# A change to a kernel

A Trainium2 kernel in raw Bass. Each change is traced through the code before it is run; then its result is given, and at the end why.

## The inputs

From the reference program:

~~~python
D_MODEL = 1024
BATCH = 1
SEQ = 256
DEPTH = 1
DEC_BATCH = 8
DEC_SEQ = 4
PAST_LEN = 2048
PAGE_SIZE = 128
DN_HEADS = 4
DN_DK = 128
DN_DV = 128
DN_KEY = DN_HEADS * DN_DK
DN_VAL = DN_HEADS * DN_DV
DN_CONV = 4
DN_CONV_DIM = 2 * DN_KEY + DN_VAL
DN_CHUNK = 64
SSM_INNER = D_MODEL
SSM_HEADDIM = 64
SSM_HEADS = SSM_INNER // SSM_HEADDIM
SSM_GROUPS = 2
SSM_STATE = 128
SSM_CONV = 4
SSM_CONV_DIM = SSM_INNER + 2 * SSM_GROUPS * SSM_STATE
SSM_CHUNK = 64
MOE_GROUPS = 4
MOE_PER_GROUP = 8
MOE_EXPERTS = MOE_GROUPS * MOE_PER_GROUP
MOE_TOPK = 2
MOE_FF = D_MODEL // 4
EPS = 1e-6
IN_SIZES = (DN_CONV_DIM, DN_VAL, DN_HEADS, DN_HEADS,
            SSM_CONV_DIM, SSM_INNER, SSM_HEADS,
            D_MODEL, D_MODEL)
D_IN_PROJ = sum(IN_SIZES)
kernel_name = 'hybrid_gdn_ssd_hmoe_adaln_step'
~~~

The reference program's inputs, by name, type and shape:

~~~text
x_prompt: float32 [1, 256, 1024]
x_sample: float32 [8, 4, 1024]
c_prompt: float32 [1, 1024]
c_sample: float32 [8, 1024]
state_dn_conv: float32 [1, 8, 3, 1536]
state_dn_rec: float32 [1, 8, 4, 128, 128]
state_ssm_conv: float32 [1, 8, 3, 1536]
state_ssm_rec: float32 [1, 8, 16, 64, 128]
w_ada: float32 [1, 1024, 6144]
b_ada: float32 [1, 6144]
norm_mix_w: float32 [1, 1024]
w_in: float32 [1, 1024, 6680]
dn_conv_w: float32 [1, 4, 1536]
dn_A_log: float32 [1, 4]
dn_dt_bias: float32 [1, 4]
dn_norm_w: float32 [1, 128]
w_dn_out: float32 [1, 512, 1024]
ssm_conv_w: float32 [1, 4, 1536]
ssm_conv_b: float32 [1, 1536]
ssm_A_log: float32 [1, 16]
ssm_dt_bias: float32 [1, 16]
ssm_D: float32 [1, 16]
ssm_norm_w: float32 [1, 1024]
w_ssm_out: float32 [1, 1024, 1024]
w_out: float32 [1, 1024, 1024]
norm_ffn_w: float32 [1, 1024]
w_group_router: float32 [1, 1024, 4]
b_group_router: float32 [1, 4]
w_expert_router: float32 [1, 1024, 32]
b_expert_router: float32 [1, 32]
w_exp_gate: float32 [1, 32, 1024, 256]
w_exp_up: float32 [1, 32, 1024, 256]
w_exp_down: float32 [1, 32, 256, 1024]
w_ada_final: float32 [1024, 2048]
b_ada_final: float32 [2048]
final_norm_w: float32 [1024]
~~~

## The kernel

This version passes the check below. Parts that the changes do not touch are left out, as marked.

~~~python
from contextlib import ExitStack
import concourse.bass as bass
from concourse import mybir
F32 = mybir.dt.float32
I32 = mybir.dt.int32
ALU = mybir.AluOpType
ACT = mybir.ActivationFunctionType
AX = mybir.AxisListType
P = 128
D = 1024
KT = D // P
SEQ = 256
NB, NT = 8, 4
SMP = NB * NT
TOK = SEQ + SMP
# ... lines 16 to 18 left out
NC = 1 + NB
CPAD = 32
DH = 4
SH = 16
HD = 64
NG = DH + SH
QKV = 1536
NQ = QKV // P
NU = 2 * NQ
# ... lines 28 to 32 left out
ADA_N = 512
# ... lines 34 to 41 left out
ST = SLOTS // P
ESLOT = 4
ETURN = 2 * ESLOT
EXW = 3 * D * FF // P
# ... lines 46 to 54 left out
def hybrid_step(nc, T, O):
    ctx = ExitStack()
    with ctx:
        def sb(name, shape, dt=F32):
            return ctx.enter_context(nc.sbuf_tensor(name, shape, dt))
        sems = {}
        def S(name):
            if name not in sems:
                sems[name] = ctx.enter_context(nc.semaphore(name))
            return sems[name]
        ident = sb("ident", [P, P])
        ones = sb("ones", [P, P])
        tri = sb("tri", [P, P])
        neg = sb("neg", [P, P])
        tri_s = sb("tri_s", [SMP, SMP])
# ... lines 70 to 75 stand in the diff
        xT = sb("xT", [P, KT, TOK])
        modT = sb("modT", [P, 64, NC])
        colA = sb("colA", [P, A_ROWS])
        colB = sb("colB", [P, B_ROWS])
        scl = sb("scl", [P, KT, NC])
        gsm = sb("gsm", [P, 3, 24])
# ... lines 82 to 84 left out
        wsm = sb("wsm", [P, KT, 24])
        c_new = sb("c_new", [P, NU, 27])
        MIX = 28970
        NA = MIX + (NU + ZT) * TOK
        arena = sb("arena", [P, NA])
        def carve(at, *shape, parts=P):
            n = 1
            for d in shape:
                n *= d
            assert at + n <= NA, (at, shape)
            ap = arena[0:parts, at:at + n]
            if len(shape) == 2:
                ap = ap.rearrange("p (a b) -> p a b", b=shape[1])
            if len(shape) == 3:
                ap = ap.rearrange("p (a b c) -> p a b c", b=shape[1], c=shape[2])
            return ap, at + n
        CO, at = carve(MIX, NU, TOK)
        ZC, at = carve(at, ZT, TOK)
        at = 0
        ada_ring, w_ring = [], []
        for _ in range(2):
            v, at = carve(at, KT, ADA_N)
            ada_ring.append(v)
        for _ in range(2):
            v, at = carve(at, KT, WN)
            w_ring.append(v)
        cst, _ = carve(KT * ADA_N, NU, P, parts=27)
        U, at = carve(at, NU, ROW)
        cv_at = at
        cv, at = carve(at, NQ, CROW)
        dn_halo, q = carve(cv_at, QKV, parts=NB * HALO)
        ssm_halo, q = carve(q, QKV, parts=NB * HALO)
        tabA, q = carve(q, P, parts=A_ROWS)
        tabB, q = carve(q, P, parts=B_ROWS)
        c_tok, _ = carve(at, D, parts=NC)
        HN, at = carve(at, KT, TOK)
        sq, _ = carve(at, KT, TOK)
        x_tok, at = carve(at, 3, D)
# ... lines 123 to 128 stand in the diff
        YI, _ = carve(at, 2, 512)
        EB, at = carve(at, 8, P)
        Qd, at = carve(at, DH, P)
        CBd, _ = carve(at, 8, P)
        Lt, at = carve(at, DH, P)
        Mk, at = carve(at, DH, P)
        CE, _ = carve(at, 8, P)
        CE_s, _ = carve(at, NB, SMP)
        Y, at = carve(at, DH, P)
        Yt, at = carve(at, DH, P)
        Wt, at = carve(at, DH, P)
        kTok, at = carve(at, DH, P)
        vTok, at = carve(at, DH, P)
        Yt_c, Y_c, Mk_c, L_c = (m[:, :, c:c + HF] for m in (Yt, Mk) for c in (0, HF))
        R, at = carve(at, DH, P)
        xdt, at = carve(at, 8, HD)
        xw, at = carve(at, 8, HD)
# ... lines 146 to 156 stand in the diff
        Km, at = carve(at, NB, DH, SMP)
        q = at - NB * DH * SMP - 2 * DH * P - 2 * NB * P - P
        CBd2, q = carve(q, 8, P)
        CE2, q = carve(q, 8, P)
        Rs, _ = carve(at - NB * DH * SMP, DH, P)
        o_s, _ = carve(at - NB * DH * SMP, DH, SMP)
        Sd, at = carve(at, DH, P)
        hT, at = carve(at, SH, HD)
        w_dn, at = carve(0, DH, D)
        w_so, at = carve(at, KT, D)
        w_o, at = carve(at + 2 * 8 * P, KT, D)
        merged, at = carve(at, KT, TOK)
        mtmp, at = carve(at, 2, TOK)
        assert at <= MIX
        at = 0
# ... lines 172 to 177 left out
        H2, at = carve(at, KT, TOK)
        XsT, at = carve(2 * EXW, KT, SLOTS)
        ys_at = at
        YsT, at = carve(at, KT, SLOTS)
        tok_at = at
        h2_tok, at = carve(at, 3, D)
        Pm, at = carve(at, 3, SLOTS)
        iota, at = carve(at, SLOTS)
# ... lines 186 to 201 left out
        Ys, _ = carve(2 * EXW, ST, D)
# ... lines 203 to 207 left out
        y_fin, _ = carve(ys_at, KT, TOK)
        o_tok, _ = carve(0, 3, D)
# ... lines 210 to 215 left out
        bias_row = sb("bias_row", [P, NG])
        alog_row = sb("alog_row", [P, NG])
        dcol = sb("dcol", [SH, NC])
        sp = sb("sp", [P, 3, NG])
        t1 = sb("t1", [P, 3, NG])
        t2 = sb("t2", [P, 3, NG])
        G = sb("G", [P, 3, NG])
        csum = sb("csum", [P, 3, NG])
        ecs = sb("ecs", [P, 3, NG])
        dte = sb("dte", [P, 3, NG])
# ... lines 226 to 231 left out
        ps = ctx.enter_context(nc.psum_tensor("ps", [P, 8, 512], F32))
        def heads(i, n, cols, parts=P, width=P):
            k = -(-n * width // 512)
            v = ps[0:parts, i:i + k, :].rearrange("p a (h c) -> p (a h) c", c=width)
            return v[:, 0:n, 0:cols]
# ... lines 237 to 299 left out
        def tail_pe(e):
            mm, tr = nc.tensor.matmul, nc.tensor.transpose
# ... lines 302 to 380 left out
            with e.Fori(0, E // ETURN) as i:
                bounds = [e.value_load(tab[0:1, 0, bass.ds(i * ETURN, 1)], min_val=0, max_val=5 * E - 1)]
                for s in range(ETURN):
# ... lines 384 to 387 left out
                    with e.Fori(bounds[s], bounds[s + 1]) as c:
# ... lines 389 to 396 left out
                        tr(ps[:, 1, 0:P], h_row[:], ident[:, :]).then_inc(S("h_mm"), 1)
# ... lines 398 to 441 left out
        def tail_act(e, inverse_root, prompt_modulated):
# ... lines 443 to 450 left out
            for t, (o, p) in enumerate(TILES):
                for half in range(2):
                    e.wait_ge(S("h2t_mm"), 2 * t + half + 1)
                    act(h2_tok[0:p, t, half * 512:(half + 1) * 512], ps[0:p, 2 + 2 * t + half if t < 2 else 6 + half, :],
                        ACT.Copy).then_inc(S("h2_tok"), 1)
# ... lines 456 to 458 left out
            for k in range(KT):
                e.wait_ge(S("xs_mm"), k + 1)
                b = 4 + 2 * (k % 2)
                act(XsT[:, k, 0:PAIRS], ps[:, b:b + 2, :].rearrange("p a n -> p (a n)")[:, 0:PAIRS], ACT.Copy).then_inc(S("xs"), 1)
# ... lines 463 to 466 left out
            def result_copied(n):
                e.wait_ge(S("yrow_mm"), n + 1)
                e.wait_ge(S("ys_w"), n + 1)
                act(y_col.rearrange("p m n -> p (m n)"), ps[:, 3, :], ACT.Copy).then_inc(S("y_col"), 1)
            with e.Fori(0, E // ETURN) as i:
                first = e.value_load(tab[0:1, 0, bass.ds(i * ETURN, 1)], min_val=0, max_val=5 * E - 1)
                for s in range(ETURN):
                    end, slot = expert_end(e, i, s)
                    with e.Fori(first, end) as c:
                        off = window(e, c, first, slot)
                        e.wait_ge(S("gu_mm"), c + 1)
                        act(xwin, XsT[:, :, bass.ds(off, CW)], ACT.Copy).then_inc(S("xwin"), 1)
# ... lines 479 to 482 left out
                        act(hact[:].rearrange("p f n -> p (f n)"), ps[:, 1, 0:P], ACT.Copy).then_inc(S("hact"), 1)
# ... lines 484 to 487 left out
            for s in range(ST):
                w = min(P, PAIRS - s * P)
                for half in range(2):
                    i = 2 * s + half
                    e.wait_ge(S("ys_mm"), i + 1)
                    act(Ys[0:w, s, half * 512:(half + 1) * 512], ps[0:w, 4 + i % 4, :], ACT.Copy).then_inc(S("ys"), 1)
# ... lines 494 to 499 left out
            for t, (o, p) in enumerate(TILES):
                for half in range(2):
                    i = 2 * t + half
                    e.wait_ge(S("ot_mm"), i + 1)
                    act(o_tok[0:p, t, half * 512:(half + 1) * 512], ps[0:p, 2 + i, :], ACT.Copy).then_inc(S("o_tok"), 1)
        def tail_dve(e, link, norm_scale, modulated, samples_modulated):
            v = nc.vector
            tt, ts, stt = v.tensor_tensor, v.tensor_scalar, v.scalar_tensor_tensor
            for m in range(KT):
# ... lines 509 to 514 left out
                tt(merged[:, m, :], mtmp[:, 0, :], mtmp[:, 1, :], ALU.add).then_inc(S("merged"), 1)
            def gated_add(m, src, gate, sem):
# ... lines 517 to 522 left out
                tt(xT[:, m, SEQ:TOK], xT[:, m, SEQ:TOK], mtmp[:, 0, 0:SMP], ALU.add).then_inc(S(sem), 1)
# ... lines 524 to 618 left out
        def _(e):
            def load(dst, src, s):
                e.dma_start(dst, src).then_inc(S(s), 16)
            stores = [0]
            def store(dst, src):
                e.dma_start(dst, src).then_inc(S("stored"), 16)
# ... lines 625 to 678 left out
            for h in range(DH):
                load(Sin[:, h], T["state_dn_rec"][0, :, h].rearrange("b k v -> k b v"), "sin_ld")
            hs_in = T["state_ssm_rec"][0].rearrange("b h p n -> (h p) b n")
            hs_out = O["ssm_rec_s"][0].rearrange("b h p n -> (h p) b n")
            e.wait_ge(S("cstate"), NU // 4)
            for name, c0 in (("dn_conv", 0), ("ssm_conv", NQ)):
                store(O[name + "_p"][0, 0], cst[0:3, c0:c0 + NQ, :].rearrange("p a b -> p (a b)"))
                store(O[name + "_s"][0].rearrange("b t c -> (b t) c"),
# ... lines 687 to 705 stand in the diff
            store(O["dn_rec_p"][0, 0].rearrange("h k v -> k h v"), Sd)
            e.wait_ge(S("ht_out"), 2)
            store(O["ssm_rec_p"][0, 0].rearrange("(j a) p n -> (a p) j n", a=2), hT_out)
            tail_loads(e, load, store)
            e.wait_ge(S("stored"), 16 * stores[0])
        @block.gpsimd
        def _(e):
            n = [0]
            def link(ins):
                n[0] += 1
                ins.then_inc(S("pool_chain"), 1)
                e.wait_ge(S("pool_chain"), n[0])
            g = nc.gpsimd
            tail_pool_early(e, link)
            def select(ap, pattern, base, mult, op=ALU.is_ge, fill=0.0):
                link(g.affine_select(out=ap, in_=ap, pattern=pattern, base=base, channel_multiplier=mult,
                                     compare_op=op, fill=fill))
# ... lines 723 to 730 left out
            select(tri[:], [[1, P]], 0, -1)
            link(g.memset(neg[:], 0.0))
            select(neg[:], [[1, P]], 0, -1, fill=NEG)
            for m, start, fill in ((tri_s, 1.0, 0.0), (neg_s, 0.0, NEG)):
                link(g.memset(m[:], start))
                select(m[:], [[1, SMP]], 0, -1, fill=fill)
                select(m[:].rearrange("p (b t) -> p b t", t=NT), [[-NT, NB], [0, NT]], 0, 1, fill=fill)
            link(g.memset(same_s[:], 1.0))
            select(same_s[:].rearrange("p (b t) -> p b t", t=NT), [[-NT, NB], [0, NT]], 0, 1)
            select(same_s[:].rearrange("p (b t) -> p b t", t=NT), [[NT, NB], [0, NT]], NT - 1, -1)
# ... lines 741 to 746 stand in the diff
                odd = level[:, l, :].rearrange("p (n c s) -> p n c s", c=2, s=s)[:, :, 1, :]
                link(g.memset(odd, 1.0))
                select(odd, [[-2 * s, P // (2 * s)], [0, s]], 0, 1)
                select(odd, [[2 * s, P // (2 * s)], [0, s]], s - 1, -1)
# ... lines 751 to 753 left out
            g.affine_select(out=hv, in_=hv, pattern=[[-2, KT], [-1, 2], [0, HD]], base=0, channel_multiplier=1,
# ... lines 755 to 757 left out
            for b in range(NB):
                c0 = SROW + b * STEP + NT
# ... lines 760 to 765 left out
            for b in range(NB):
                c0 = SEQ + b * NT
                link(g.tensor_copy(out=Km[:, b, :, b * NT:(b + 1) * NT], in_=CO[:, DH:2 * DH, c0:c0 + NT]))
# ... lines 769 to 794 stand in the diff
                l = tr(ps[:, 1, k * NC:(k + 1) * NC], c_tok[:, k * P:(k + 1) * P], ident[0:NC, 0:NC])
            l.then_inc(S("first_mm"), 1)
            e.wait_ge(S("tab_ld"), 16 * 10)
            tr(ps[:, 0, 0:A_ROWS], tabA, ident[0:A_ROWS, 0:A_ROWS])
            tr(ps[:, 0, 128:128 + B_ROWS], tabB, ident[0:B_ROWS, 0:B_ROWS]).then_inc(S("first_mm"), 1)
# ... lines 800 to 805 left out
            def ada_transposed(slot, bank):
                tr(ps[:, bank, P:2 * P], mod_rows[:, slot, :], ident[:, :]).then_inc(S("mod_mm"), 1)
# ... lines 808 to 831 left out
            for i, halo in enumerate((dn_halo, ssm_halo)):
                for m in range(NQ):
                    l = tr(ps[:, 2 + i, m * 24:(m + 1) * 24], halo[:, m * P:(m + 1) * P], ident[0:24, 0:24])
                l.then_inc(S("halo_mm"), 1)
            e.wait_ge(S("hn"), 1)
            e.wait_ge(S("x_mod"), KT)
# ... lines 838 to 844 stand in the diff
            def project(i, first):
                for sl in range(2):
# ... lines 847 to 849 left out
                    for m in range(2):
                        for k in range(KT):
                            l = mm(ps[:, 2 + 2 * sl + m, 0:TOK], w_ring[sl][:, k, m * P:(m + 1) * P], HN[:, k, :],
# ... lines 853 to 865 left out
            for m in range(2 * DH):
                if m >= 2:
                    e.wait_ge(S("qk_ln"), m - 1)
                mm(ps[:, m % 2, 0:TOK], ones[:, :], sq[:, m, :], start=True, stop=True).then_inc(S("qk_mm"), 1)
            e.wait_ge(S("consts"), 2)
# ... lines 871 to 879 stand in the diff
            for j in range(KT):
                l = mm(ps[:, 7, 16 + j * NC:16 + (j + 1) * NC], head_rows[:, j, :], dcol[:], start=True, stop=True)
# ... lines 882 to 900 left out
            def ssd_front(n, t, g):
                (o, p), (bc, bb, cb, cs, bx, by, bh, bm) = TILES[t], (SSD_S if t == 2 else SSD_P)[0]
                U_ = tri if p == P else tri_s
                B_, C_ = CO[:, 20 + g, o:o + p], CO[:, 22 + g, o:o + p]
                for h in range(8):
                    l = mm(heads(cs, 8, p)[:, h], G[0:p, t, DH + 8 * g + h:DH + 8 * g + h + 1].broadcast_to([p, P]), U_[0:p, 0:p],
# ... lines 907 to 917 stand in the diff
                    for b in range(NB):
# ... lines 919 to 925 stand in the diff
                e.wait_ge(S("s_ready"), 2 * n + g + 1)
                if t == 2:
                    e.wait_ge(S("hst"), 8 * (g + 1))
                for j in range(4):
                    for a in range(2):
                        h = 2 * j + a
                        out = heads(by, 4, p)[HD * a:HD * (a + 1), j]
                        l = mm(out, xdt[0:p, h, :], CBd_[0:p, h, 0:p], start=True, stop=(t != 1))
                        if t == 1:
                            l = mm(out, hT[:, 8 * g + h, :], CE_[:, h, :], start=False, stop=True)
                if t == 2:
# ... lines 937 to 941 left out
                    for c in range(2):
                        for j in range(4):
                            l = tr(ps[:, 6 + c, j * P:(j + 1) * P], YI[:, c, j * P:(j + 1) * P], ident[:, :])
                l.then_inc(S("y_mm"), 1)
                if t != 2:
                    mm(ps[:, bh, :], Bt[0:p, :], xw[0:p, :, :].rearrange("p a b -> p (a b)"), start=True, stop=True).then_inc(S("dh_mm"), 1)
                else:
                    e.wait_ge(S("bm"), g + 1)
                    for j in range(4):
                        if j == 2:
# ... lines 952 to 960 stand in the diff
                e.wait_ge(S("o_sq"), n + 1)
                mm(heads(bank, DH, p), ones[:, :], sqm[:, :, 0:p], start=True, stop=True).then_inc(S("o_ms"), 1)
            def ssd_squares(n, t, g):
                p, bm = TILES[t][1], (SSD_S if t == 2 else SSD_P)[0][7][g]
                e.wait_ge(S("y_sq"), 2 * n + g + 1)
                for j in range(4):
                    l = mm(ps[:, bm, 0:p], ones[:, :], sqm[:, j, 0:p], start=(j == 0), stop=(j == 3))
                l.then_inc(S("y_ms"), 1)
            lv, mk = [0], [0]
            for n, t in enumerate(ORDER):
# ... lines 971 to 977 left out
                for h in range(DH):
                    l = mm(heads(0, DH, p)[:, h], G[0:p, t, h:h + 1].broadcast_to([p, P]), U_[0:p, 0:p], start=True, stop=True)
                l.then_inc(S("dn_sums"), 1)
                for h in range(DH):
                    mm(heads(1, DH, p)[:, h], beta[0:p, t, h:h + 1].broadcast_to([p, P]), ident[0:p, 0:p], start=True, stop=True)
                for h in range(DH):
                    k_, q_ = CO[:, DH + h, o:o + p], CO[:, h, o:o + p]
# ... lines 985 to 991 stand in the diff
                    e.wait_ge(S("km"), 1)
                    e.wait_ge(S("sin_ld"), 64)
                    for h in range(DH):
                        for b in range(NB):
                            l = mm(heads(6, DH, P, p)[:, h], Km[:, b, h, :], Sin[:, h, b, :], start=(b == 0), stop=(b == NB - 1))
# ... lines 997 to 1019 left out
                else:
# ... lines 1021 to 1056 left out
                    l.then_inc(S("wy_mm"), 1)
                    ssd_y(n, t, 1)
                    e.wait_ge(S("y_up"), lv[0] + 1)
# ... lines 1060 to 1066 stand in the diff
                bo, bs, bm = DN_S if t == 2 else DN_P
                e.wait_ge(S("vnew"), n + 1)
                for h in range(DH):
                    out = heads(bo, DH, p)[:, h]
                    l = mm(out, vnew[0:p, h, :], Qd[0:p, h, 0:p], start=True, stop=(t != 1))
                    if t == 1:
                        l = mm(out, Sd[:, h, :], qe[:, h, :], start=False, stop=True)
                if t == 2:
# ... lines 1075 to 1080 left out
                    for c in range(2):
                        for h in range(DH):
                            l = tr(ps[:, 6 + c, h * P:(h + 1) * P], YI[:, c, h * P:(h + 1) * P], ident[:, :])
                l.then_inc(S("o_mm"), 1)
                if t != 2:
                    for h in range(DH):
                        l = mm(heads(bs, DH, P)[:, h], kd[0:p, h, :], vnew[0:p, h, :], start=True, stop=True)
                    l.then_inc(S("ds_mm"), 1)
                else:
                    for h in range(DH):
# ... lines 1091 to 1099 stand in the diff
                if t != 2:
                    o_squares(n, t, bm)
                if t == 2:
                    for g in range(2):
                        e.wait_ge(S("o_out"), n + 1)
                        if g:
                            e.wait_ge(S("y_out"), 1)
                            e.wait_ge(S("hs_new"), 4)
                        else:
                            e.wait_ge(S("sin_new"), DH)
# ... lines 1110 to 1120 left out
        def _(e):
            act = nc.scalar.activation
            n_ = [0]
            def link(ins):
                n_[0] += 1
                ins.then_inc(S("act_chain"), 1)
                e.wait_ge(S("act_chain"), n_[0])
            e.wait_ge(S("c_ld"), 32)
            act(c_tok, c_tok, ACT.Silu).then_inc(S("c_silu"), 1)
            for k in range(KT):
                e.wait_ge(S("x_mm"), k + 1)
                act(xT[:, k, :], ps[:, k % 4 + 2, 0:TOK], ACT.Copy).then_inc(S("xT"), 1)
# ... lines 1133 to 1152 left out
            def evac(i, kind, blk=True):
                for m in range(4):
                    if m == 2 and blk:
                        e.wait_ge(S("ada_mm"), i + 4)
                        act(mod_rows[:, 0, :], ps[:, 6, 0:P], ACT.Copy).then_inc(S("mod_row"), 1)
                    e.wait_ge(S("proj_mm"), i * 4 + (m + 1))
                    src = ps[:, 2 + m, 0:TOK]
                    if kind[0] == "u":
# ... lines 1161 to 1163 left out
                        act(dst[:, SROW:ROW].rearrange("p (b t) -> p b t", t=STEP)[:, :, HALO:STEP],
                            src[:, SEQ:TOK].rearrange("p (b t) -> p b t", t=NT), ACT.Copy).then_inc(S("proj_read"), 1)
# ... lines 1166 to 1168 left out
            def mod_evac(i):
                e.wait_ge(S("mod_mm"), i + 4)
                act(modT[:, bass.ds(i * 4 + 12, 4), :], ps[:, 6, P:2 * P].rearrange("p (m c) -> p m c", c=CPAD)[:, :, 0:NC],
                    ACT.Copy).then_inc(S("mod_read"), 1)
# ... lines 1173 to 1194 left out
            e.wait_ge(S("co"), NQ)
            act(sq, CO[:, 0:2 * DH, :], ACT.Square).then_inc(S("qk_sq"), 1)
# ... lines 1197 to 1210 left out
            act(EL2[:].rearrange("p a b -> p (a b)"), ps[:, 1, 0:NG * NB], ACT.Exp).then_inc(S("sums"), 1)
# ... lines 1212 to 1215 left out
            for i in range(NU // 4):
                e.wait_ge(S("cstate_mm"), i + 1)
                act(cst[:, 4 * i:4 * i + 4, :].rearrange("p a b -> p (a b)"), ps[0:27, i % 2, :], ACT.Copy).then_inc(S("cstate"), 1)
# ... lines 1219 to 1226 left out
            def ssd_decays(n, t, g):
# ... lines 1228 to 1230 left out
                if t == 2:
                    for b in range(NB):
                        e.wait_ge(S("hst_mm"), 8 * g + b + 1)
                        act(HsT[:, b, :], ps[:, 5 + b % 2, :], ACT.Copy).then_inc(S("hst"), 1)
                    e.wait_ge(S("inter_mm"), g + 2)
                    act(YI, ps[:, 6:8, :], ACT.Copy).then_inc(S("inter"), 1)
# ... lines 1237 to 1246 left out
            for n, t in enumerate(ORDER):
# ... lines 1248 to 1256 left out
                if t == 2:
                    act(Yt[0:p, :, 0:p], heads(0, DH, p, p), ACT.Copy).then_inc(S("yt"), 1)
                    e.wait_ge(S("w_mm"), 1)
                    act(Wt[0:p, :, 0:p], heads(1, DH, p, p), ACT.Copy).then_inc(S("w"), 1)
                    lv += 1
                else:
                    act(Yt_c, heads(0, DH, HF, P, HF), ACT.Copy).then_inc(S("yt"), 1)
                    for l in range(1, 7):
                        e.wait_ge(S("w_mm"), lv + 1)
                        r = slice(0 if l < 6 else HF, P)
                        act(Wt[r, :, 0:HF], ps[r, 1, 0:DH * HF].rearrange("p (h c) -> p h c", c=HF), ACT.Copy).then_inc(S("w"), 1)
# ... lines 1268 to 1274 left out
                            ssd_norm(n, t, 0)
                            ssd_bounds(n, t, 1)
# ... lines 1277 to 1283 stand in the diff
                bo, bs, bm = DN_S if t == 2 else DN_P
                if t == 2:
                    e.wait_ge(S("inter_mm"), 1)
                    act(YI, ps[:, 6:8, :], ACT.Copy).then_inc(S("inter"), 1)
# ... lines 1288 to 1302 left out
            for i in range(2):
                e.wait_ge(S("ht_mm"), i + 1)
                act(hT_out[:, 4 * i:4 * i + 4, :].rearrange("p a b -> p (a b)"), ps[:, 2 + i, :], ACT.Copy).then_inc(S("ht_out"), 1)
            tail_act(e, inverse_root, prompt_modulated)
        @block.vector
        def _(e):
            v = nc.vector
            tt, ts, stt = v.tensor_tensor, v.tensor_scalar, v.scalar_tensor_tensor
            n_ = [0]
            def link(ins):
                n_[0] += 1
                ins.then_inc(S("dve_chain"), 1)
                e.wait_ge(S("dve_chain"), n_[0])
# ... lines 1316 to 1348 left out
            modulated(HN)
            samples_modulated(HN, SHIFT1, 1)
            e.nop().then_inc(S("hn"), 1)
            for i in range(2):
                e.wait_ge(S("halo_mm"), i + 1)
                for b in range(NB):
                    l = v.tensor_copy(U[:, NQ * i:NQ * (i + 1), SROW + b * STEP:SROW + b * STEP + HALO],
                                      ps[:, 2 + i, 0:NQ * 24].rearrange("p (m r) -> p m r", r=24)[:, :, 3 * b:3 * b + 3])
                l.then_inc(S("halo_read"), 1)
# ... lines 1358 to 1365 stand in the diff
            tt(t1[:], t1[:], a, ALU.max).then_inc(S("gsm_arg"), 1)
            e.wait_ge(S("gsm_f"), 1)
            link(ts(t2[:], t1[:], 1.0, None, ALU.add))
            link(ts(sp[:], t2[:], -1.0, 1e-30, ALU.add, ALU.add))
            link(v.reciprocal(sp[:], sp[:]))
            link(tt(sp[:], sp[:], t1[:], ALU.mult))
# ... lines 1372 to 1383 left out
            tt(GM[:], G[0:SMP, 2, :].unsqueeze(2).broadcast_to([SMP, NG, NB]),
               seq_of[:].unsqueeze(1).broadcast_to([SMP, NG, NB]), ALU.mult).then_inc(S("gates"), 1)
            for first, conv in ((0, colA[:, A_CONV:A_CONV + 48]), (NQ, colB[:, B_CONV:B_CONV + 48])):
                for m in range(NQ):
# ... lines 1388 to 1393 left out
                    for i in range(1, 4):
                        l = stt(acc, u[:, i:i + CROW], conv[:, NQ * i + m:NQ * i + m + 1], acc, ALU.mult, ALU.add)
# ... lines 1396 to 1399 left out
            stt(CO[:, 0:DH, :], sq[:, 0:DH, :], P ** -0.5, CO[:, 0:DH, :], ALU.mult, ALU.mult)
            link(tt(CO[:, DH:2 * DH, :], sq[:, DH:2 * DH, :], CO[:, DH:2 * DH, :], ALU.mult))
            e.nop().then_inc(S("qk_normed"), 1)
            e.wait_ge(S("sums_mm"), 1)
# ... lines 1404 to 1413 stand in the diff
            link(v.tensor_copy(drep[:].rearrange("p a b -> p (a b)"), ps[:, 7, 16:16 + KT * NC]))
            e.nop().then_inc(S("drep"), 1)
# ... lines 1416 to 1421 left out
            def ssd_front(n, t, g):
                p, (bc, bb, cb, cs, bx, by, bh, bm) = TILES[t][1], (SSD_S if t == 2 else SSD_P)[0]
                ng = neg if p == P else neg_s
                hs = slice(DH + 8 * g, DH + 8 * g + 8)
# ... lines 1426 to 1428 left out
                for h in range(8):
                    c = DH + 8 * g + h
# ... lines 1431 to 1439 stand in the diff
                l = tt(CBd_[0:p, :, 0:p], D2[0:p, :, 0:p], ps[0:p, bc:bc + 1, 0:p].broadcast_to([p, 8, p]), ALU.mult)
                if t == 1:
                    l = tt(CE_[:, :, 0:p], EB[:, :, 0:p], CO[:, 22 + g:23 + g, o:o + p].broadcast_to([P, 8, p]), ALU.mult)
                if t == 2:
                    l = tt(CE_s.rearrange("p b (h t) -> p h b t", t=NT), EB[:, :, 0:p].rearrange("p h (b t) -> p h b t", t=NT),
                           CO[:, 22 + g, o:o + p].rearrange("p (b t) -> p b t", t=NT).unsqueeze(1).broadcast_to([P, 8, NB, NT]),
                           ALU.mult)
                l.then_inc(S("s_ready"), 1)
            def ssd_y(n, t, g):
                (o, p), ((bc, bb, cb, cs, bx, by, bh, bm), (CBd_, CE_, R_)) = TILES[t], SSD_S if t == 2 else SSD_P
                hs = slice(DH + 8 * g, DH + 8 * g + 8)
# ... lines 1451 to 1455 left out
                if t == 2:
                    for a in range(2):
                        half = slice(HD * a, HD * (a + 1))
                        for j in range(4):
                            r = R_[half, j, 0:p].rearrange("p (c b t) -> p c b t", c=2, t=NT)
                            inter = ps[half, 6:8, j * P:(j + 1) * P].rearrange("p c (b h t) -> p c b h t", h=8, t=NT)
                            l = tt(r, r, inter[:, :, :, 2 * j + a, :], ALU.add)
                    link(l)
                tt(R_[:, :, 0:p], R_[:, :, 0:p], ZC[:, 4 + 4 * g:8 + 4 * g, o:o + p], ALU.mult).then_inc(S("y1"), 1)
                if t == 2:
# ... lines 1466 to 1472 stand in the diff
                    dh = heads(bh, 8, HD, P, HD)
                    if t == 0:
                        v.tensor_copy(hg, dh).then_inc(S("ht"), 1)
                    else:
                        link(tt(hg, hg, elast[:, t, hs].unsqueeze(2).broadcast_to([P, 8, HD]), ALU.mult))
                        tt(hg, hg, dh, ALU.add).then_inc(S("ht"), 1)
            def ssd_out(n, t, g):
                (o, p), R_ = TILES[t], (SSD_S if t == 2 else SSD_P)[1][2]
                e.wait_ge(S("y_root"), 2 * n + g + 1)
                for j in range(4):
                    c = B_SNORM + 4 * g + j
                    l = stt(CO[:, NQ + 4 * g + j, o:o + p], R_[:, j, 0:p], colB[:, c:c + 1], rs[:, 0, 0:p], ALU.mult, ALU.mult)
                l.then_inc(S("y_out"), 1)
            lv = [0]
            for n, t in enumerate(ORDER):
                o, p = TILES[t]
                ng = neg if p == P else neg_s
                e.wait_ge(S("dn_eb"), n + 1)
                for h in range(DH):
# ... lines 1492 to 1501 stand in the diff
                tt(Qd[0:p, :, 0:p], heads(3, DH, p, p), dec, ALU.mult)
                lo, hi = slice(0, HF), slice(HF, P)
                if t == 2:
                    def lev(l):
                        return level[0:p, l:l + 1, 0:p].broadcast_to([p, DH, p])
                    link(tt(Lt[0:p, :, 0:p], heads(1, DH, p, p), Lt[0:p, :, 0:p], ALU.mult))
                    link(tt(Y[0:p, :, 0:p], Lt[0:p, :, 0:p], lev(0), ALU.mult))
                    tt(Mk[0:p, :, 0:p], Lt[0:p, :, 0:p], lev(1), ALU.mult).then_inc(S("mk"), 1)
                    link(tt(Y[0:p, :, 0:p], ident[0:p, 0:p].unsqueeze(1).broadcast_to([p, DH, p]), Y[0:p, :, 0:p], ALU.subtract))
# ... lines 1511 to 1537 left out
                for l_ in range(1, 7 if t != 2 else 2):
# ... lines 1539 to 1545 left out
                    if t == 2:
                        tt(Y[0:p, :, 0:p], Y[0:p, :, 0:p], heads(2, DH, p, p), ALU.subtract).then_inc(S("y_up"), 1)
# ... lines 1548 to 1552 left out
                    else:
                        ts(Y[lo, :, hi], heads(2, DH, HF, P, HF)[lo], -1.0, None, ALU.mult).then_inc(S("y_up"), 1)
# ... lines 1555 to 1571 left out
                if t == 2:
                    e.wait_ge(S("inter_mm"), 1)
                    for h in range(DH):
                        tt(Sin[:, h], Sin[:, h], EL2[:, h, :].unsqueeze(2).broadcast_to([P, NB, P]), ALU.mult)
                    e.wait_ge(S("o_mm"), 1)
                    link(v.tensor_copy(out=o_s, in_=heads(bo, DH, SMP)))
                    for b in range(NB):
                        at_ = slice(b * NT, (b + 1) * NT)
                        inter = ps[:, 6 + b // 4, :].rearrange("p (h b t) -> p h b t", h=DH, b=4)[:, :, b % 4, at_]
                        l = tt(o_s[:, :, at_], o_s[:, :, at_], inter, ALU.add)
                    link(l)
# ... lines 1583 to 1589 stand in the diff
                    if t == 0:
                        l = v.tensor_copy(Sd, heads(bs, DH, P))
                    else:
                        for h in range(DH):
                            l = stt(Sd[:, h, :], Sd[:, h, :], elast[:, t, h:h + 1], heads(bs, DH, P)[:, h], ALU.mult, ALU.add)
                    l.then_inc(S("sd_new"), 1)
                e.wait_ge(S("o_root"), n + 1)
                on = CO[:, 0:DH, o:o + p]
# ... lines 1598 to 1630 left out
~~~

## The check

Each version is built for the chip and then run in the instruction-level simulator with its race detector on. The run must end, and the outputs must be finite and agree with the reference within bounds. A version can fail by a data race, a semaphore race, a deadlock, NaN or inf, wrong values, a read of memory that it has not written, or a refusal by the build. The simulator fills memory that was never written with NaN and refuses most reads of bytes that still belong to an earlier tile.

## Change 1, to the kernel above

~~~diff
--- before.py
+++ after.py
@@ -70,6 +70,8 @@
         neg_s = sb("neg_s", [SMP, SMP])
         same_s = sb("same_s", [SMP, SMP])
         seq_of = sb("seq_of", [SMP, NB])
+        quad = sb("quad", [P, 4, 2])
+        pair = sb("pair", [P, 2])
         level = sb("level", [P, 7, P])
         head_rows = sb("head_rows", [SH, KT, P])
         eps_c = sb("eps_c", [P, 1])
@@ -123,6 +125,7 @@
         at = 0
         Sin, at = carve(at, DH, NB, P)
         Hs, at = carve(at, 4, NB, P)
+        Hs_g = (Hs, carve(0, 4, NB, P)[0])
         HsT, at = carve(at, NB, 4 * P)
         hT_out, _ = carve(at, KT, P)
         D2, at = carve(at, 8, P)
@@ -146,11 +149,9 @@
         vnew, at = carve(at, DH, P)
         kd, at = carve(at, DH, P)
         qe, at = carve(at, DH, P)
-        Bm, _ = carve(at, NB, P, parts=SMP)
-        Vm = []
-        for _ in range(2):
-            v, at = carve(at, NB, P, parts=SMP)
-            Vm.append(v)
+        Vm, at = carve(at, DH, 2, P)
+        Bm, _ = carve(at, 2, P)
+        at += NB * P
         Bt, at = carve(at, P)
         rs, at = carve(at, DH, P)
         sqm, at = carve(at, DH, P)
@@ -687,19 +688,19 @@
                       cst[3:27, c0:c0 + NQ, :].rearrange("p a b -> p (a b)"))
             e.wait_ge(S("stored"), 64)
             for j in range(4):
-                load(Hs[:, j], hs_in[j * P:(j + 1) * P], "hs_ld")
+                load(Hs_g[0][:, j], hs_in[j * P:(j + 1) * P], "hs_ld")
             for h in range(DH):
                 e.wait_ge(S("sin_new"), h + 1)
                 store(O["dn_rec_s"][0, :, h].rearrange("b k v -> k b v"), Sin[:, h])
+            e.wait_ge(S("stored"), 16 * stores[0])
+            e.wait_ge(S("hs_ld"), 64)
+            for j in range(4):
+                load(Hs_g[1][:, j], hs_in[(4 + j) * P:(5 + j) * P], "hs_ld")
             for g in range(2):
                 for j in range(4):
                     e.wait_ge(S("hs_new"), 4 * g + j + 1)
-                    e.dma_start(hs_out[(4 * g + j) * P:(4 * g + j + 1) * P], Hs[:, j]).then_inc(S("hs_stored"), 16)
-                e.wait_ge(S("hs_stored"), 64 * (g + 1))
-                if g == 0:
-                    for j in range(4):
-                        load(Hs[:, j], hs_in[(4 + j) * P:(5 + j) * P], "hs_ld")
-            e.wait_ge(S("stored"), 16 * stores[0])
+                    e.dma_start(hs_out[(4 * g + j) * P:(4 * g + j + 1) * P], Hs_g[g][:, j]).then_inc(S("hs_stored"), 16)
+            e.wait_ge(S("hs_stored"), 128)
             load(w_dn, T["w_dn_out"][0].rearrange("(k p) n -> p k n", p=P), "wout_ld")
             load(w_so, T["w_ssm_out"][0].rearrange("(k p) n -> p k n", p=P), "wout_ld")
             e.wait_ge(S("sd_new"), 2)
@@ -741,6 +742,12 @@
             link(g.memset(seq_of[:], 1.0))
             select(seq_of[:], [[-NT, NB]], 0, 1)
             select(seq_of[:], [[NT, NB]], NT - 1, -1)
+            link(g.memset(quad[:], 1.0))
+            select(quad[:], [[-40, 4], [-NT, 2]], 0, 1)
+            select(quad[:], [[40, 4], [NT, 2]], NT - 1, -1)
+            link(g.tensor_tensor(out=pair[:], in0=quad[:, 0, :], in1=quad[:, 1, :], op=ALU.add))
+            for i in range(2, 4):
+                link(g.tensor_tensor(out=pair[:], in0=pair[:], in1=quad[:, i, :], op=ALU.add))
             link(g.memset(level[:], 0.0))
             for l in range(7):
                 s = 1 << l
@@ -769,26 +776,31 @@
             e.nop().then_inc(S("km"), 1)
             e.wait_ge(S("vnew"), 1)
             for h in range(DH):
-                if h >= 2:
-                    e.wait_ge(S("sin_mm"), h - 1)
-                link(g.tensor_tensor(out=Vm[h % 2], in0=vnew[0:SMP, h:h + 1, :].broadcast_to([SMP, NB, P]),
-                                     in1=seq_of[:].unsqueeze(2).broadcast_to([SMP, NB, P]), op=ALU.mult))
+                link(g.tensor_tensor(out=Vm[:, h], in0=vnew[:, h:h + 1, :].broadcast_to([P, 2, P]),
+                                     in1=pair[:].unsqueeze(2).broadcast_to([P, 2, P]), op=ALU.mult))
                 e.nop().then_inc(S("vm"), 1)
             for h in range(2):
                 e.wait_ge(S("bt"), h + 1)
-                e.wait_ge(S("sin_mm"), DH)
-                link(g.tensor_tensor(out=Bm, in0=Bt[0:SMP, :].unsqueeze(1).broadcast_to([SMP, NB, P]),
-                                     in1=seq_of[:].unsqueeze(2).broadcast_to([SMP, NB, P]), op=ALU.mult))
+                if h:
+                    e.wait_ge(S("hs_mm"), 4)
+                link(g.tensor_tensor(out=Bm, in0=Bt.unsqueeze(1).broadcast_to([P, 2, P]),
+                                     in1=pair[:].unsqueeze(2).broadcast_to([P, 2, P]), op=ALU.mult))
                 e.nop().then_inc(S("bm"), 1)
                 e.wait_ge(S("hst_mm"), 8 * (h + 1))
                 for j in range(4):
-                    link(g.tensor_tensor(out=Hs[:, j], in0=Hs[:, j],
+                    link(g.tensor_tensor(out=Hs_g[h][:, j], in0=Hs_g[h][:, j],
                                          in1=drep[:, 4 * h + j, 0:NB].unsqueeze(2).broadcast_to([P, NB, P]), op=ALU.mult))
                     e.nop().then_inc(S("hs_decayed"), 1)
             tail_pool(e, link)
         @block.tensor
         def _(e):
             mm, tr = nc.tensor.matmul, nc.tensor.transpose
+            def four(t, out, cols, rhs, start=True, stop=True):
+                if t < 2:
+                    return mm(out, cols, rhs, start=start, stop=stop)
+                for i in range(4):
+                    l = mm(out[SMP * i:SMP * (i + 1)], cols, rhs, start=start, stop=stop)
+                return l
             e.wait_ge(S("consts"), 1)
             e.wait_ge(S("c_silu"), 1)
             for k in range(KT):
@@ -838,7 +850,7 @@
             e.wait_ge(S("small_ld"), 16 * 8)
             for t, (o, p) in enumerate(TILES):
                 for k in range(KT):
-                    l = mm(ps[0:p, 1, t * 24:(t + 1) * 24], HN[:, k, o:o + p], wsm[:, k, :], start=(k == 0), stop=(k == KT - 1))
+                    l = four(t, ps[:, 1, t * 24:(t + 1) * 24], HN[:, k, o:o + p], wsm[:, k, :], start=(k == 0), stop=(k == KT - 1))
             l.then_inc(S("gsm_mm"), 1)
             e.wait_ge(S("halo_read"), 2)
             e.wait_ge(S("mod_read"), 4)
@@ -871,9 +883,8 @@
             e.wait_ge(S("gates"), 2)
             e.wait_ge(S("qk_ln"), 2 * DH)
             for t, (o, p) in enumerate(TILES):
-                mm(ps[0:p, 0, t * NG:(t + 1) * NG], (tri if p == P else tri_s)[0:p, 0:p], G[0:p, t, :], start=True, stop=True)
-                mm(ps[0:p, 0, 64 + t * NG:64 + (t + 1) * NG], (ones if p == P else same_s)[0:p, 0:p], G[0:p, t, :],
-                   start=True, stop=True)
+                four(t, ps[:, 0, t * NG:(t + 1) * NG], (tri if p == P else tri_s)[:], G[0:p, t, :])
+                four(t, ps[:, 0, 64 + t * NG:64 + (t + 1) * NG], (ones if p == P else same_s)[:], G[0:p, t, :])
             mm(ps[:, 1, 0:NG * NB], ones[0:SMP, :], GM[:].rearrange("p a b -> p (a b)"), start=True, stop=True)
             mm(ps[0:SH, 7, 0:NB], G[0:SMP, 2, DH:NG], seq_of[:], start=True, stop=True).then_inc(S("sums_mm"), 1)
             e.wait_ge(S("dcol"), 1)
@@ -907,11 +918,15 @@
                            start=True, stop=True)
                 l.then_inc(S("s_sums"), 1)
                 mm(ps[0:p, bc, 0:p], B_, C_, start=True, stop=True)
-                tr(ps[0:p, bb, cb:cb + P], B_, ident[:, :])
+                if t < 2:
+                    tr(ps[:, bb, cb:cb + P], B_, ident[:, :])
+                else:
+                    four(t, ps[:, bb, cb:cb + P], B_, ident[:, :])
                 if t != 2 and g:
                     e.wait_ge(S("ht"), 2 * t + 1)
                 for j in range(4):
-                    l = tr(heads(bx, 4, P, p)[:, j], CO[:, NQ + 4 * g + j, o:o + p], ident[:, :])
+                    x_ = CO[:, NQ + 4 * g + j, o:o + p]
+                    l = tr(heads(bx, 4, P)[:, j], x_, ident[:, :]) if t < 2 else four(t, heads(bx, 4, P)[:, j], x_, ident[:, :])
                 l.then_inc(S("s_mm"), 1)
                 if t == 2:
                     e.wait_ge(S("hs_ld"), 64 * (g + 1))
@@ -919,7 +934,7 @@
                         if b >= 2:
                             e.wait_ge(S("hst"), 8 * g + b - 1)
                         for j in range(4):
-                            l = tr(ps[:, 5 + b % 2, j * P:(j + 1) * P], Hs[:, j, b, :], ident[:, :])
+                            l = tr(ps[:, 5 + b % 2, j * P:(j + 1) * P], Hs_g[g][:, j, b, :], ident[:, :])
                         l.then_inc(S("hst_mm"), 1)
             def ssd_y(n, t, g):
                 p, ((bc, bb, cb, cs, bx, by, bh, bm), (CBd_, CE_, R_)) = TILES[t][1], SSD_S if t == 2 else SSD_P
@@ -952,9 +967,11 @@
                             ssd_squares(n, t, g)
                         if j >= 2:
                             e.wait_ge(S("hs_new"), 4 * g + j - 1)
-                        for c in range(2):
-                            l = mm(ps[:, 1 + 2 * (j % 2) + c, :], xw[0:p, 2 * j:2 * j + 2, :].rearrange("p a b -> p (a b)"),
-                                   Bm[:, 4 * c:4 * c + 4, :].rearrange("p b v -> p (b v)"), start=True, stop=True)
+                        for i in range(4):
+                            r = slice(SMP * i, SMP * (i + 1))
+                            l = mm(ps[:, 1 + i, 2 * P * (j % 2):2 * P * (j % 2 + 1)],
+                                   xw[r, 2 * j:2 * j + 2, :].rearrange("p a b -> p (a b)"),
+                                   Bm[r].rearrange("p b v -> p (b v)"), start=True, stop=True)
                         l.then_inc(S("hs_mm"), 1)
             def o_squares(n, t, bank):
                 p = TILES[t][1]
@@ -985,7 +1002,10 @@
                     mm(heads(2, DH, p, p)[:, h], k_, k_, start=True, stop=True)
                     mm(heads(3, DH, p, p)[:, h], k_, q_, start=True, stop=True)
                 for h in range(DH):
-                    tr(heads(4, DH, P, p)[:, h], CO[:, DH + h, o:o + p], ident[:, :])
+                    if t < 2:
+                        tr(heads(4, DH, P)[:, h], CO[:, DH + h, o:o + p], ident[:, :])
+                    else:
+                        four(t, heads(4, DH, P)[:, h], CO[:, DH + h, o:o + p], ident[:, :])
                     l = tr(heads(5, DH, P, p)[:, h], CO[:, 2 * DH + h, o:o + p], ident[:, :])
                 l.then_inc(S("dn_mm"), 1)
                 if t == 2:
@@ -1060,7 +1080,7 @@
                     lv[0] += 1
                 e.wait_ge(S("r"), n + 1)
                 for h in range(DH):
-                    l = mm(heads(0, DH, P, p)[:, h], Y[0:p, h, 0:p], R[0:p, h, :], start=True, stop=True)
+                    l = four(t, heads(0, DH, P)[:, h], Y[0:p, h, 0:p], R[0:p, h, :])
                 l.then_inc(S("vnew_mm"), 1)
                 if t != 2:
                     ssd_squares(n, t, 1)
@@ -1091,9 +1111,10 @@
                         e.wait_ge(S("vm"), h + 1)
                         if h >= 2:
                             e.wait_ge(S("sin_new"), h - 1)
-                        for c in range(2):
-                            l = mm(ps[:, 2 * (h % 2) + c, :], kd[0:p, h, :],
-                                   Vm[h % 2][:, 4 * c:4 * c + 4, :].rearrange("p b v -> p (b v)"), start=True, stop=True)
+                        for i in range(4):
+                            r = slice(SMP * i, SMP * (i + 1))
+                            l = mm(ps[:, i, 2 * P * (h % 2):2 * P * (h % 2 + 1)], kd[r, h, :],
+                                   Vm[r, h].rearrange("p b v -> p (b v)"), start=True, stop=True)
                         l.then_inc(S("sin_mm"), 1)
                         if h == 1:
                             o_squares(n, t, bm)
@@ -1277,7 +1298,7 @@
                         if l == 5:
                             ssd_decays(n, t, 1)
                 e.wait_ge(S("vnew_mm"), n + 1)
-                act(vnew[0:p], heads(0, DH, P, p), ACT.Copy).then_inc(S("vnew"), 1)
+                act(vnew, heads(0, DH, P), ACT.Copy).then_inc(S("vnew"), 1)
                 if t != 2:
                     ssd_norm(n, t, 1)
                     e.wait_ge(S("y_out"), 2 * n + 2)
@@ -1358,8 +1379,8 @@
             e.wait_ge(S("gsm_mm"), 1)
             e.wait_ge(S("consts"), 1)
             for t, (o, p) in enumerate(TILES):
-                v.tensor_copy(gsm[0:p, t, NG:24], ps[0:p, 1, t * 24 + NG:t * 24 + 24])
-                l = tt(gsm[0:p, t, 0:NG], ps[0:p, 1, t * 24:t * 24 + NG], bias_row[0:p, :], ALU.add)
+                v.tensor_copy(gsm[:, t, NG:24], ps[:, 1, t * 24 + NG:t * 24 + 24])
+                l = tt(gsm[:, t, 0:NG], ps[:, 1, t * 24:t * 24 + NG], bias_row[:], ALU.add)
             link(l)
             a = gsm[:, :, 0:NG]
             link(ts(t1[:], a, -1.0, None, ALU.mult))
@@ -1404,10 +1425,10 @@
             link(v.memset(csum[:], 0.0))
             link(v.memset(dte[:], 0.0))
             for t, (o, p) in enumerate(TILES):
-                l = v.tensor_copy(csum[0:p, t, :], ps[0:p, 0, t * NG:(t + 1) * NG])
+                l = v.tensor_copy(csum[:, t, :], ps[:, 0, t * NG:(t + 1) * NG])
             link(l)
             for t, (o, p) in enumerate(TILES):
-                l = tt(dte[0:p, t, :], ps[0:p, 0, 64 + t * NG:64 + (t + 1) * NG], csum[0:p, t, :], ALU.subtract)
+                l = tt(dte[:, t, :], ps[:, 0, 64 + t * NG:64 + (t + 1) * NG], csum[:, t, :], ALU.subtract)
             link(l)
             e.nop().then_inc(S("dte_arg"), 1)
             e.wait_ge(S("drep_mm"), 1)
@@ -1431,9 +1452,9 @@
                     l = stt(D2[0:p, h, 0:p], heads(cs, 8, p, p)[:, h], csum[0:p, t, c:c + 1], ng[0:p, 0:p], ALU.subtract, ALU.add)
                 l.then_inc(S("s_arg"), 1)
                 e.wait_ge(S("s_mm"), 2 * n + g + 1)
-                v.tensor_copy(Bt[0:p, :], ps[0:p, bb, cb:cb + P]).then_inc(S("bt"), 1)
-                link(tt(xdt[0:p], heads(bx, 8, HD, p, HD), sp[0:p, t, hs].unsqueeze(2).broadcast_to([p, 8, HD]), ALU.mult))
-                tt(xw[0:p], xdt[0:p], dte[0:p, t, hs].unsqueeze(2).broadcast_to([p, 8, HD]), ALU.mult)
+                v.tensor_copy(Bt, ps[:, bb, cb:cb + P]).then_inc(S("bt"), 1)
+                link(tt(xdt, heads(bx, 8, HD, P, HD), sp[:, t, hs].unsqueeze(2).broadcast_to([P, 8, HD]), ALU.mult))
+                tt(xw, xdt, dte[:, t, hs].unsqueeze(2).broadcast_to([P, 8, HD]), ALU.mult)
             def ssd_decays(n, t, g):
                 (o, p), ((bc, bb, cb, cs, bx, by, bh, bm), (CBd_, CE_, R_)) = TILES[t], SSD_S if t == 2 else SSD_P
                 e.wait_ge(S("s_exp"), 2 * n + g + 1)
@@ -1466,7 +1487,8 @@
                     for j in range(4):
                         e.wait_ge(S("hs_mm"), 4 * g + j + 1)
                         e.wait_ge(S("hs_decayed"), 4 * g + j + 1)
-                        tt(Hs[:, j], Hs[:, j], heads(1 + 2 * (j % 2), NB, P), ALU.add).then_inc(S("hs_new"), 1)
+                        hs_ = Hs_g[g][:, j].rearrange("p (i b) n -> p i (b n)", i=4)
+                        tt(hs_, hs_, ps[:, 1:5, 2 * P * (j % 2):2 * P * (j % 2 + 1)], ALU.add).then_inc(S("hs_new"), 1)
                 else:
                     e.wait_ge(S("dh_mm"), 2 * t + g + 1)
                     hg = hT[:, 8 * g:8 * g + 8, :]
@@ -1492,10 +1514,10 @@
                     l = stt(D2[0:p, h, 0:p], heads(0, DH, p, p)[:, h], csum[0:p, t, h:h + 1], ng[0:p, 0:p], ALU.subtract, ALU.add)
                 l.then_inc(S("dn_arg"), 1)
                 e.wait_ge(S("dn_mm"), n + 1)
-                v.tensor_copy(kTok[0:p], heads(4, DH, P, p))
+                v.tensor_copy(kTok, heads(4, DH, P))
                 link(v.tensor_copy(vTok[0:p], heads(5, DH, P, p)))
                 for h in range(DH):
-                    ts(kd[0:p, h, :], kTok[0:p, h, :], dte[0:p, t, h:h + 1], None, ALU.mult)
+                    ts(kd[:, h, :], kTok[:, h, :], dte[:, t, h:h + 1], None, ALU.mult)
                 e.wait_ge(S("dn_exp"), n + 1)
                 dec = D2[0:p, 0:DH, 0:p]
                 link(tt(Lt[0:p, :, 0:p], heads(2, DH, p, p), dec, ALU.mult))
@@ -1583,7 +1605,8 @@
                     e.nop().then_inc(S("o_sum"), 1)
                     for h in range(DH):
                         e.wait_ge(S("sin_mm"), h + 1)
-                        tt(Sin[:, h], Sin[:, h], heads(2 * (h % 2), NB, P), ALU.add).then_inc(S("sin_new"), 1)
+                        sin_ = Sin[:, h].rearrange("p (i b) v -> p i (b v)", i=4)
+                        tt(sin_, sin_, ps[:, 0:4, 2 * P * (h % 2):2 * P * (h % 2 + 1)], ALU.add).then_inc(S("sin_new"), 1)
                 else:
                     e.wait_ge(S("ds_mm"), t + 1)
                     e.wait_ge(S("o_mm"), n + 1)
~~~

### Trace

1. Hunks in order.
 - `quad` [P,4,2] and `pair` [P,2] are new SBUF tensors, built by Pool.
 - `Hs_g` names two state buffers, `Hs` and a carve at 0.
 - `Vm` becomes [P,DH,2,P]; `Bm` becomes [P,2,P] beside it.
 - The sync queue loads the second `Hs` half into `Hs_g[1]` earlier (`stored`, `hs_ld`, `hs_stored`).
 - Pool builds `Vm` and `Bm` with `pair`; the `sin_mm` waits go and an `hs_mm` wait comes.
 - PE gains `four`, used for gates, sums, B, x, k and vnew of tile 2.
 - The state matmuls split into four 32-row groups: banks 1 to 4 for `Hs`, banks 0 to 3 for `Sin`, a 256-column half per parity.
 - ACT and DVE copies widen to 128 partitions; the DVE state adds read four banks.

2. Is the mask right? The first select keeps p - 40i - 4b >= 0; the second, called with base 3 and multiplier -1, keeps 40i + 4b + 3 - p >= 0. So i=0 keeps 0..7, i=1 keeps 40..47, i=2 keeps 80..87, i=3 keeps 120..127. In group i, replicated token p - 32i is 8i + 4b + 0..3, which is sample 2i+b. Each row of `pair` gets at most one nonzero term. Every Pool write is linked. The mask is correct.

3. Are the replicas written? `four` for t=2 takes a 32-column stationary operand and writes partitions 32i..32i+31, i = 0..3. The Trainium skill (TensorE) takes the column tile from the output's start partition, at 0/32/64/96, so these are legal. For vnew, K is `Y[0:p, h, 0:p]`, 32 rows at partition 0, with `R[0:p, h, :]`. For B, `mm` with `ident` as moving operand gives B transposed, [32,128]. In the gates projection, four groups are open in one bank, but in four different quadrants, so their start flags do not clear one another. The sums groups hold one matmul each.

4. Do widened reads find written bytes? `gsm[:, t, ...]` reads `ps[:, 1, ...]`, filled by `four`; `bias_row` is [P, NG], but its load is left out. `csum` and `dte` read all partitions of bank 0, filled. `kTok` reads `heads(4, DH, P)`, `xdt` reads bank bx and `Bt` bank bb, all filled by `four`. `vnew` reads `heads(0, DH, P)`, filled. `Vm` and `Bm` multiply these by `pair`, all finite. This closes on the printed lines.

5. Space and aliasing. The old two `Vm` buffers took 2·8·128 = 2048 elements. The new `Vm` takes 4·2·128 = 1024 and `at += NB * P` adds 1024, so the offset is unchanged. `CBd2` lies on `Vm` and `CE2` begins on `Bm`. The alias assignments to the SSD sets are left out. The sample tile runs first (`vnew` 1, `bt` 1 and 2), and DVE passes `hs_mm` 8 before leaving its sample state updates, so later DVE writes into that region follow the last `Bm` read. `Bm` no longer lies on `Vm`, so dropping the `sin_mm` wait is sound. The second `Bm` write waits `hs_mm` 4, after all four j of g=0.

6. Is `Hs_g[1]` safe over `Sin`? Both start at 0 with 4·8·128 = 4096 elements. The load comes after `e.wait_ge(S("stored"), 16 * stores[0])`, which covers every `Sin` store. `sin_new` comes from DVE after `inter_mm` and `sin_mm`, so PE's reads of `Sin` are over. The second batch also waits `hs_ld` 64, so a count of 64 cannot mix batches. PE waits `hs_ld` 128 for g=1. The `w_dn` load over offset 0 follows `hs_stored` 128. No cycle appears: `sin_new` 4 needs only `sin_mm`, which PE issues before the g loop.

7. Row groups. `kd[r, h, :]` and `Vm[r, h]` start at partition 32i, so each group is row tile i. The Trainium skill (PSUM) says different row tiles may not access one bank at the same time. Within each of the two loops row tile i always writes bank i (or 1+i), so there PE does not collide with itself.

8. The DVE side of those banks. The old code wrote `ps[:, 2 * (h % 2) + c, :]`: h=0 in banks 0,1 and h=1 in banks 2,3. The new code writes `ps[:, i, 2 * P * (h % 2):2 * P * (h % 2 + 1)]`: h=0 in banks 0..3, columns 0..255, and h=1 in the same banks 0..3, columns 256..511. DVE reads `ps[:, 0:4, 2 * P * (h % 2):...]`. Can PE write a bank while DVE reads it? The only guards are `vm` >= h+1 and, for h >= 2, `sin_new` >= h-1.
 - h=0: PE writes after `vm` 1 and raises `sin_mm` 1. DVE reads after that.
 - h=1: PE waits `vm` 2 only, not `sin_new` 1. Nothing orders it with DVE's h=0 read. DVE has `o_s` work first, so this pair may miss in time.
 - h=2: PE waits `vm` 3 and `sin_new` 1. DVE raises `sin_new` 1 at the end of its h=0 add and goes to h=1, whose `sin_mm` 2 is already given. DVE reads banks 0..3, columns 256..511, while PE writes banks 0..3, columns 0..255. Pool no longer holds `vm` 3 behind `sin_mm`.
 - h=3: PE waits `sin_new` 2, and DVE's h=2 read can overlap it in the same way.

9. Do separate columns rescue this? The Trainium skill (PSUM) says a TensorE write and a VectorE access to one bank and 32-partition quadrant at once raise an error even at disjoint columns of the bank, and that the guard must be by bank and quadrant. Here the stationary operand has 128 columns, so PE writes all four quadrants, and DVE reads all 128 partitions. Bytes do not overlap, but the banks do.

10. The `Hs` loop repeats it. At j=0 PE writes banks 1..4, columns 0..255; j=1 needs no `hs_new` and writes banks 1..4, columns 256..511, while DVE may read j=0. At j=2 PE waits `hs_new` 4g+1, with DVE then free to read j=1. The old banks 1,2 against 3,4 kept those apart. Crossing from g=0 to g=1 waits `hs_new` 4, and from `Sin` to `Hs` waits `sin_new` 4, so those edges hold.

11. Values in the adds: `Sin[:, h].rearrange("p (i b) v -> p i (b v)", i=4)` pairs sample 2i+b with bank i, columns 128b + v, matching the matmul output. `Hs` matches likewise. The arithmetic agrees with the mask.

12. Weighing: mask, replication, aliasing and semaphore counts close. The one fault found is the loss of bank separation in the double buffer, met first in the `Sin` loop, h=2 matmuls against DVE's h=1 add at the latest, then in the `Hs` loop. The forecast is a PSUM bank conflict between PE writes and DVE reads. The doubt is whether the detector judges PSUM by bank or only by bytes; if by bytes, the version would pass.

Verdict before the run: it fails with a data race (chance of passing: 30 in 100).

### Result

The version failed with a data race.

~~~text
PsumBankConflict: PSUM bank conflict (core 0): DVE READ(ps) and the earlier PE WRITE(ps) both use PSUM bank 0, partitions 0-31, and nothing orders them: the earlier instruction is PE instruction #1257 and engine DVE is only synchronized with PE instructions through #1256.
Prior Instruction I-1877 :  PE Matmult wait:S[vm]>=2 out=[dt.float32@ps_set+256:[[4096, 128], [1, 256]]] in=[dt.float32@arena_set+21760:[[43946, 32], [1, 256]], dt.float32@arena_set+20608:[[43946, 32], [1, 128]]] start_tensor_calc=True stop_tensor_calc=True tile_size=(32, 128) tile_position=(0, 0) 
Current Instruction I-5531 : DVE TensorTensor wait:S[sin_mm]>=1 out=[dt.float32@arena_set:[[43946, 128], [1, 1024]]] in=[dt.float32@arena_set:[[43946, 128], [1, 1024]], dt.float32@ps_set:[[4096, 128], [512, 4], [1, 256]]] op=AluOpType.add  update:S[sin_new]++1
~~~

## Trying a fix

Step 8's h=1 pair fails: I-1877 (`vm` 2, offset 256) writes bank 0 beside I-5531's h=0 read, which `sin_mm` 1 orders only through #1256. PE must await each DVE add, also in step 10's loop and at its exit; alternate banks would meet 6 and 7.

~~~diff
--- before.py
+++ after.py
@@ -966,6 +966,6 @@
                         if j == 2:
                             ssd_squares(n, t, g)
-                        if j >= 2:
-                            e.wait_ge(S("hs_new"), 4 * g + j - 1)
+                        if j:
+                            e.wait_ge(S("hs_new"), 4 * g + j)
                         for i in range(4):
                             r = slice(SMP * i, SMP * (i + 1))
@@ -974,4 +974,5 @@
                                    Bm[r].rearrange("p b v -> p (b v)"), start=True, stop=True)
                         l.then_inc(S("hs_mm"), 1)
+                    e.wait_ge(S("hs_new"), 4 * g + 4)
             def o_squares(n, t, bank):
                 p = TILES[t][1]
@@ -1110,6 +1111,6 @@
                     for h in range(DH):
                         e.wait_ge(S("vm"), h + 1)
-                        if h >= 2:
-                            e.wait_ge(S("sin_new"), h - 1)
+                        if h:
+                            e.wait_ge(S("sin_new"), h)
                         for i in range(4):
                             r = slice(SMP * i, SMP * (i + 1))
~~~

Each group now starts after DVE finished the previous add, so no PE write shares a bank with that read, and the exit wait covers j=3. No cycle shows: `sin_new` h needs only `sin_mm` h, and `hs_new` 4g+j needs matmuls and decays already issued or independent of PE's next group. The `y_sq` wait at j=2 follows `y1`, which precedes the adds. A second fault in left-out bank tables or widened reads is the remaining doubt. Chance of passing: 77 in 100.

The patched version passed the check.

The pass confirms that PE and DVE are now ordered at the reported pair. It does not prove the `Hs` or exit hunks singly, and no chip ran it. The patch cures the fault, giving up PE's overlap with the preceding add. "PE must await each DVE add" is too strong: DVE could wait for both heads before its first add, and PE for both adds before it writes the next pair. "needs only `sin_mm` h" omits `o_mm` and `inter_mm`, raised earlier. Whether the g=1 exit wait is needed, and what is said of `y_sq`, rest on left-out lines; at g=0 the printed `hs_new` 4 wait already holds. "No PE write shares a bank with that read" also rests on the left-out bank tables, because PE writes the squares inside both loops.

## Why change 1 failed

Step 9's rule, from the PSUM page it names, decides: TensorE writes and VectorE reads need ordering by bank and quadrant; disjoint columns do not suffice. Before the change, even heads used banks 0,1 and odd heads 2,3 (for `Hs`, 1,2 and 3,4), so waiting two groups back sufficed. A chip is exposed too: if the accesses coincide, it raises `PSUM_COLLISION` and the read mostly returns wrong data.

The trace in hindsight. Steps 8 and 9 decided it and hold: shared banks under a parity double buffer, with the bank and quadrant rule. Step 8 listed the reported pair as unordered; its remark that the pair "may miss in time" did not matter, because the detector asks for order.

Step 12's "at the latest" gave a bound, and the reported pair is earlier, within that bound.

The result settles step 12's doubt: the detector judges PSUM by bank, not only by bytes. The failing run stopped before the `Hs` fault of step 10; the patched version orders that loop as well.

Step 5 rested on left-out alias lines. Step 4's "This closes on the printed lines" was too strong, since the `bias_row` load and the bank tables are left out. Step 6's "`sin_new` 4 needs only `sin_mm`" omits `o_mm` and `inter_mm`, on which DVE waits first; the patched run met no deadlock there.

To carry over. When a PSUM double buffer moves from separate banks to column halves of the same banks, recheck each producer and consumer wait by bank and quadrant, because waits sized for separate banks may no longer keep two engines from using one bank and quadrant at the same time.
